# A change to a kernel

A Trainium2 kernel in raw Bass. Each change is traced through the code before it is run; then its result is given, and at the end why.

## The inputs

From the reference program:

~~~python
D_MODEL = 1024
BATCH = 1
SEQ = 2048
DEPTH = 1
DEC_BATCH = 1
DEC_SEQ = 64
PAST_LEN = 128
CHUNK = 64
ATTN_HEADS = 4
ATTN_HEAD_DIM = D_MODEL // 16
D_ATTN_QK = ATTN_HEADS * 2 * ATTN_HEAD_DIM
D_ATTN = ATTN_HEADS * 2 * ATTN_HEAD_DIM
REC_HEADS = 4
REC_KEY_DIM = D_MODEL // 8
REC_VAL_DIM = D_MODEL // 8
D_REC_K = REC_HEADS * REC_KEY_DIM
D_REC = REC_HEADS * REC_VAL_DIM
D_MIX = D_ATTN + D_REC
SPLIT_SIZES = (D_ATTN_QK, D_ATTN_QK, D_ATTN, D_ATTN, D_REC_K, D_REC_K, D_REC, D_REC)
PROJ_WIDTH = 2 * D_ATTN_QK + 2 * D_ATTN + 2 * D_REC_K + 2 * D_REC
Q_BLOCK = 128
EPS = 1e-6
ATTN_SCALE = ATTN_HEAD_DIM ** -0.5
kernel_name = 'hybrid_diffattn_hgrn2_streaming'
_drawn_inputs = setup_inputs
def setup_inputs(seed: int = 0) -> dict:
    key = jax.random.key(seed)
    ks = jax.random.split(key, 13)
    nrm = jax.random.normal
    f32 = jnp.float32
    return {
        'x_prompt': nrm(ks[0], (BATCH, SEQ, D_MODEL), f32),
        'x_sample': nrm(ks[1], (DEC_BATCH, DEC_SEQ, D_MODEL), f32),
        'cache_k': nrm(ks[2], (DEPTH, DEC_BATCH, PAST_LEN, ATTN_HEADS, 2 * ATTN_HEAD_DIM), f32),
        'cache_v': nrm(ks[3], (DEPTH, DEC_BATCH, PAST_LEN, ATTN_HEADS, 2 * ATTN_HEAD_DIM), f32),
        'state_h': 0.5 * nrm(ks[4], (DEPTH, DEC_BATCH, REC_HEADS, REC_KEY_DIM, REC_VAL_DIM), f32),
        'norm_g': 1.0 + 0.02 * nrm(ks[5], (DEPTH, D_MODEL), f32),
        'w_in': nrm(ks[6], (DEPTH, D_MODEL, PROJ_WIDTH), f32) * D_MODEL ** -0.5,
        'lambda_qk': 0.1 * nrm(ks[7], (DEPTH, 4, ATTN_HEAD_DIM), f32),
        'subln_g': 1.0 + 0.02 * nrm(ks[8], (DEPTH, 2 * ATTN_HEAD_DIM), f32),
        'rec_lb': 0.1 * nrm(ks[9], (DEPTH + 1, D_REC_K), f32),
        'rec_norm_g': 1.0 + 0.02 * nrm(ks[10], (DEPTH, REC_VAL_DIM), f32),
        'w_out': nrm(ks[11], (DEPTH, D_MIX, D_MODEL), f32) * D_MIX ** -0.5,
        'final_g': 1.0 + 0.02 * nrm(ks[12], (D_MODEL,), f32),
    }
def setup_inputs(seed=0):
    import zlib
    import numpy as np
    out = dict(_drawn_inputs(seed))
    spreads = {}
    factors = {}
    for name, (base, spread) in spreads.items():
        noise = np.random.default_rng([zlib.crc32(name.encode()), seed]).standard_normal(out[name].shape)
        drawn = base * np.exp(spread * noise) if base else spread * noise
        out[name] = jnp.asarray(drawn.astype(out[name].dtype))
    for name, factor in factors.items():
        out[name] = (out[name] * factor).astype(out[name].dtype)
    return out
~~~

## The kernel

This version passes the check below. Parts that the changes do not touch are left out, as marked.

~~~python
from contextlib import ExitStack
import numpy as np
import concourse.bass as bass
from concourse import mybir
P = 128
D_MODEL = 1024
SEQ = 2048
DEC = 64
PAST = 128
HEADS = 4
HD = 64
VD = 128
CHUNK = 64
KT = D_MODEL // P
PT = SEQ // P
NT = PT + 1
SAMPLE = NT - 1
SLOTS = NT + 1
CACHE_SLOT = PT
# ... lines 20 to 22 left out
NX = NS + 2
EPS = 1e-6
SCALE = HD ** -0.5
LAM_INIT = 0.2
MASKED = -1e30
# ... lines 28 to 34 left out
def chunks_of(t):
    k0, n = keys_of(t)
    return [(k0 + c, min(512, n - c), c) for c in range(0, n, 512)]
def blocks_of(t, c):
    k0, w, _ = chunks_of(t)[c]
    return [(b, (k0 + b) // P, min(P, w - b)) for b in range(0, w, P)]
def lo_of(kt):
    if kt in LO_POOL:
        return "w_lo_pool", LO_POOL.index(kt) + 1
    return "w_lo_vec", kt + 1 - sum(j < kt for j in LO_POOL)
NCH = sum(len(chunks_of(t)) for t in range(NT))
T_USES = NCH + 3 * NT
QK_USES = 2 * NCH + 2 * NT
XRING = 3
RAWRING = 4
LO_POOL = (3, 6)
LO_PER = dict(w_lo_vec=KT - len(LO_POOL), w_lo_pool=len(LO_POOL))
EVEN, ODD = (NT + 1) // 2, NT // 2
PAIRS = PT // 2
def build(nc, x_prompt, x_sample, cache_k, cache_v, state_h, norm_g, w_in, lambda_qk, subln_g, rec_lb,
          rec_norm_g, w_out, final_g, y_prompt, y_sample, new_k_prompt, new_v_prompt, new_h_prompt,
          new_k_sample, new_v_sample, new_h_sample):
    f32, f32r, i32 = mybir.dt.float32, mybir.dt.float32r, mybir.dt.int32
    ALU, ACT, AX = mybir.AluOpType, mybir.ActivationFunctionType, mybir.AxisListType
    ctx = ExitStack()
    with ctx:
# ... lines 61 to 68 left out
        xs = nc.dram_tensor("xs", [NT, P, 2 * KT * P], f32).ap()
        mix = nc.dram_tensor("mix", [NT, P, 2, HEADS, VD], f32).ap()
        w_hi = sb("w_hi", [P, KT, 1024], f32r)
        w_lo = sb("w_lo", [P, KT, 1024], f32r)
        w_raw = sb("w_raw", [P, RAWRING, 1024])
        xr = sb("xr", [P, XRING, 2, KT, P], f32r)
        kp = sb("kp", [P, 2, SLOTS * P], f32r)
        vv = sb("vv", [P, SLOTS, VD])
        scores = sb("scores", [P, 2, SEQ])
        bias = sb("bias", [P, SEQ])
        at = sb("at", [P, 2, 512])
# ... lines 80 to 92 left out
        dd = sb("dd", [P, NX, P])
        xx = sb("xx", [P, NX, P])
# ... lines 95 to 105 left out
        junk_rows = (at[:, :, :].rearrange("p a c -> p (a c)"),
                     dd[:, 0:8, :].rearrange("p a c -> p (a c)"))
        x_raw = (w_raw[:, 0, :], w_raw[:, 3, :])
        x_norm, x_gain = w_raw[:, 1, :], w_raw[:, 2, :]
        w_raw0 = ([scores[:, m, 1024 * a:1024 * a + 1024] for m in range(2) for a in range(2)]
                  + [vv[:, 8 * a:8 * a + 8, :].rearrange("p k c -> p (k c)") for a in range(2)]
                  + [bias[:, 1024 * a:1024 * a + 1024] for a in range(2)])
        def raw_piece(weights, kt):
            return w_raw0[kt] if isinstance(weights, int) and weights == 0 else w_raw[:, kt % RAWRING, :]
        gains = kq[:, :, :, :].rearrange("p a n c -> p (a n c)")[:, 0:D_MODEL]
        heads_in = bias[:, :].rearrange("p (a c) -> p a c", a=2)
        rows_in = scores[:, 1, :].rearrange("p (a c) -> p a c", a=2)
        xn = vv[:, 0:2 * KT, :].rearrange("p (a k) c -> p a (k c)", a=2)
        kc = sb("kc", [P, P])
# ... lines 120 to 126 stand in the diff
        lb = sb("lb", [P, HEADS])
        oml = sb("oml", [P, HEADS])
        lbh = sb("lbh", [P, 2])
        lam = sb("lam", [P, 6])
        half = sb("half", [P, 2])
        ssq = sb("ssq", [P, 2])
# ... lines 133 to 143 left out
        pab = ps("pab")
# ... lines 145 to 147 left out
        PER = dict(
            w_hi_ready=KT, w_freed=KT - 1, proj_b=NT, proj_done=NT, a_evac=NT, b_evac=NT, qk_split=NT,
            nat_b=NT, pb_free=NT, z_ready=NT, gates=NT, rect_t=NT, q_t=NT, k_t=NT,
            t_evac=T_USES, qk_done=2 * NCH, kscore_done=NT, qk_free=QK_USES, neg_max=NT, prob_ready=NT,
            combined=NCH, at_t=NCH, pv_done=NT, cum_ready=NT, dist_ready=NT, decay_ready=NT, k_decayed=NT,
            q_decayed=NT, kd_t=NT, kd_evac=NT, rec_acc=NT, rec_out=NT, sumsq=NT, rs_ready=NT, fin_done=NT,
# ... lines 154 to 156 left out
        PRIME = dict(qk_split=1, pb_free=1, fin_done=1, qk_free=2, t_evac=2, gates=1,
                     k_out0=16, k_out1=16, v_out=16, mix_out0=16, mix_out1=16, h_out=16,
                     fo_mm=2, fo_add=2, y_out0=16, y_out1=16)
        PRIMED_BY = dict(gpsimd=("gates", "k_out0", "k_out1", "v_out", "mix_out0", "mix_out1", "h_out",
                                 "y_out0", "y_out1"),
                         vector=("qk_split", "pb_free", "fin_done", "qk_free", "fo_add"),
                         scalar=("t_evac",), tensor=("fo_mm",))
        assert sorted(PRIME) == sorted(sum(PRIMED_BY.values(), ()))
        S = {name: ctx.enter_context(nc.semaphore(name)) for name in list(PER) + [
            "x_in0", "x_in1", "gains_in", "const_in", "raw_in0", "raw_in1", "raw_in2", "raw_in3", "raw_in4", "raw_in5", "raw_in6", "raw_in7", "xs_out0",
            "xs_out1", "xs_out2", "xr_in0", "xr_in1", "xr_in2", "y_out0", "y_out1", "mixin0", "mixin1", "rowsin0", "rowsin1",
            "x_sq", "x_rs", "x_rs_mean", "x_rows", "x_t", "x_hi", "x_lo", "fo_rs_mean",
            "masks_ready", "table_ready", "lam_dots", "lb_shifted", "setup_exp", "vec_setup", "pool_setup",
            "apart", "fo_t", "fo_hi", "fo_lo", "fo_mm", "fo_add", "fo_sq", "fo_rs", "fo_y"]}
        def need(eng, h, name, n):
            eng.wait_ge(S[name], h * PER[name] + (PRIME.get(name, 0) + n))
# ... lines 173 to 181 left out
        for t in range(NT + 1):
            if t > 0:
                for c in range(len(chunks_of(t - 1))):
                    for m in range(2):
                        qk_use["qk", t - 1, c, m] = len(qk_use)
                        qk_index[t - 1, c, m] = len(qk_index)
                for part in range(2):
                    qk_use["rec", t - 1, part] = len(qk_use)
            if t < NT:
                t_use["rec", t] = len(t_use)
            if t > 0:
                for c in range(len(chunks_of(t - 1))):
                    t_use["at", t - 1, c] = len(t_use)
# ... lines 195 to 205 left out
        def _(sp):
            def raw_load(weights, kt):
                place = raw_piece(weights, kt)
                if weights is None:
                    sp.dma_start(place, w_out[0, kt * P:(kt + 1) * P, :]).then_inc(S[f"raw_in{kt}"], 16)
                else:
                    rows = w_in[0, kt * P:(kt + 1) * P, :].rearrange("p (g h c) -> p g h c", g=8, h=HEADS)
# ... lines 213 to 223 left out
            def xs_store(t):
                sp.wait_ge(S["x_lo"], t + 1)
                sp.dma_start(xs[t], xr[:, t % XRING].rearrange("p a k c -> p (a k c)").bitcast(f32)
                             ).then_inc(S[f"xs_out{t % XRING}"], 16)
            def x_load(t):
                slot = t % XRING
                sp.dma_start(xr[:, slot].rearrange("p a k c -> p (a k c)").bitcast(f32), xs[t]
                             ).then_inc(S[f"xr_in{slot}"], 16)
# ... lines 232 to 236 left out
            for kt in range(2, KT):
                raw_load(0, kt)
            with nc.allow_non_contiguous_dma(reason="small constants"):
# ... lines 240 to 244 left out
                for r in range(2):
                    sp.dma_start(lbr[:, r, :], rec_lb[r].rearrange("(h d) -> d h", h=HEADS)
                                 ).then_inc(S["const_in"], 16)
            def mix_store(h, t):
                need(sp, h, "fin_done", t + 1)
# ... lines 250 to 255 left out
            def load_heads(i, par):
                if not (isinstance(i, int) and i == 0):
# ... lines 258 to 262 left out
            def head(h, last):
                def one_head(ap):
                    return ap[:, bass.ds(h, 1), :].rearrange("t o d -> t (o d)")
                first = isinstance(h, int) and h == 0
                following = None if last else h + 1
                def raw_ahead(kt):
                    name, n = lo_of(RAWRING + kt)
# ... lines 270 to 272 left out
                def ahead_load(h, done, t):
                    assert (done - 1) % XRING == t
                    if first:
                        sp.wait_ge(S[f"xs_out{t}"], 16 * XR_PER[t])
                    need(sp, h, "proj_done", done)
                    apart(sp)
                    x_load(t)
                for t in range(NT):
                    if first:
# ... lines 282 to 287 left out
                    elif 1 <= t and t + 2 < NT:
                        need(sp, h, "proj_done", t)
                        apart(sp)
                        x_load(t + 2)
                    if t == 1:
                        if first:
                            need(sp, h, "proj_done", 1)
# ... lines 295 to 298 left out
                    if t == (SAMPLE if first else 2):
                        if first:
# ... lines 301 to 303 left out
                    if not last and t >= NT - 2:
# ... lines 305 to 311 left out
                    if 0 < t < SAMPLE:
                        mix_store(h, t - 1)
                for kt in range(RAWRING, KT):
                    name, n = lo_of(kt - RAWRING)
# ... lines 316 to 318 left out
                if not last:
                    ahead_load(h, NT, 1)
                mix_store(h, SAMPLE - 1)
                if last:
# ... lines 323 to 330 left out
                mix_store(h, SAMPLE)
# ... lines 332 to 338 left out
            with sp.Fori(1, HEADS - 1) as h:
                head(h, False)
            head(HEADS - 1, True)
            need(sp, HEADS - 1, "mix_out0", 16 * EVEN)
# ... lines 343 to 375 left out
            need(sp, HEADS - 1, "k_out0", 16 * EVEN)
            apart(sp)
            need(sp, HEADS - 1, "k_out1", 16 * ODD)
            apart(sp)
        @block.tensor
        def _(pe):
            mm, tr = nc.tensor.matmul, nc.tensor.transpose
            pe.wait_ge(S["masks_ready"], 1)
            prime(pe, "tensor")
            def x_transposes(t):
                pe.wait_ge(S["x_rows"], t + 1)
                if t >= 2:
                    need(pe, 0, "t_evac", t_use["k", t - 2] + 1)
                if t > 0:
                    pe.wait_ge(S["x_lo"], t)
                for kt in range(KT):
                    last = tr(tb[:, kt // 4, P * (kt % 4):P * (kt % 4) + P], x_norm[:, P * kt:P * kt + P],
                              ident[:, :])
                last.then_inc(S["x_t"], 1)
            x_transposes(0)
            def project(h, t, first):
                units = qk_units(t - 1) if t > 0 else []
                slot = t % XRING
                if first:
                    pe.wait_ge(S["x_hi"], t + 1)
# ... lines 401 to 432 stand in the diff
                need(pe, h, "q_decayed", t + 1)
                for part, blocks in enumerate((range(1, 5), range(5, NS))):
                    u = qk_use["rec", t, part]
                    need(pe, h, "qk_free", u - 1)
                    for j, b in enumerate(blocks):
                        q = NS - 2 if b == 1 else b - 2
                        last = mm(qkb[:, u % 2, P * j:P * j + P], kl[:, b, :], ql[:, q, :], start=True, stop=True)
                last.then_inc(S["kscore_done"], 1)
                need(pe, h, "fin_done", t)
                apart(pe)
                tr(oar[0:n, 1, 256:384], kl[:, 0, 0:n], ident[:, :]).then_inc(S["kd_t"], 1)
            def rec_output(h, t):
# ... lines 445 to 449 left out
                if t == SAMPLE:
                    need(pe, h, "cache_in", 48)
                s_in = state if t < PT else state_s
                mm(oar[:, 1, 0:P], st[:, :], vr[:, t % 2, :], start=True, stop=False)
                mm(oar[:, 1, 0:P], ql[:, NS - 1, :], s_in[:, :], start=False, stop=True)
                mm(oar[:, 1, P:2 * P], kd[0:n, :], vr[0:n, t % 2, :], start=True, stop=True
                   ).then_inc(S["rec_out"], 1)
            def attend(h, t, first):
                if t == SAMPLE:
                    need(pe, h, "cache_in", 48)
                need(pe, h, "fin_done", t)
                chunks = chunks_of(t)
                if first and t + 2 < NT:
                    pe.wait_ge(S["x_lo"], t + 3)
                def transposes(c):
                    u = t_use["at", t, c]
# ... lines 466 to 469 left out
                    for b, _, n in blocks_of(t, c):
                        last = tr(tb[0:n, u % 2, b:b + P], scores[:, 0, chunks[c][2] + b:chunks[c][2] + b + n],
                                  ident[:, :])
                    last.then_inc(S["at_t"], 1)
                def values(c):
                    u = t_use["at", t, c]
                    need(pe, h, "t_evac", u + 1)
                    blocks = blocks_of(t, c)
                    for j, (b, slot, n) in enumerate(blocks):
                        last = mm(oar[:, 0, 0:VD], at[0:n, u % 2, b:b + P], vv[0:n, slot, :],
                                  start=(c == 0 and j == 0), stop=(c == len(chunks) - 1 and j == len(blocks) - 1))
                    return last
                transposes(0)
                for c in range(len(chunks)):
                    if c + 1 < len(chunks):
                        transposes(c + 1)
                    last = values(c)
                last.then_inc(S["pv_done"], 1)
            def transpose_recurrence(h, t, first):
                if first and t + 1 < NT:
                    pe.wait_ge(S["x_lo"], t + 2)
                u = t_use["rec", t]
                need(pe, h, "t_evac", u - 1)
                need(pe, h, "nat_b", t + 1)
                tr(tb[:, u % 2, 0:P], nb[:, 0, :], ident[:, :])
                tr(tb[:, u % 2, P:2 * P], rc[:, 1, :], ident[:, :])
                tr(tb[:, u % 2, 2 * P:3 * P], nb[:, 1, :], ident[:, :]).then_inc(S["rect_t"], 1)
            def transpose_qk(h, t):
                u = t_use["q", t]
                need(pe, h, "t_evac", u - 1)
                need(pe, h, "qk_split", t + 1)
                for j in range(4):
                    last = tr(tb[:, u % 2, P * j:P * j + P], qn[:, j, :].bitcast(f32), ident[:, :])
                last.then_inc(S["q_t"], 1)
                u = t_use["k", t]
                need(pe, h, "t_evac", u - 1)
                if t == SAMPLE:
                    need(pe, h, "cache_split", 1)
                    for j in range(4):
                        last = tr(tb[:, u % 2, P * j:P * j + P], qn[:, (6, 4, 7, 5)[j], :].bitcast(f32), ident[:, :])
                else:
                    for j in range(2):
                        last = tr(tb[:, u % 2, P * j:P * j + P], qn[:, 4 + j, :].bitcast(f32), ident[:, :])
                last.then_inc(S["k_t"], 1)
            def qk_units(t):
                return [(c, m) for c in range(len(chunks_of(t))) for m in range(2)]
            def qk(h, t, c, m):
                if c == 0:
                    need(pe, h, "t_evac", t_use["k", t] + 1)
                k0, w, _ = chunks_of(t)[c]
                u = qk_use["qk", t, c, m]
                need(pe, h, "qk_free", u - 1)
                for part in range(2):
                    last = mm(qkb[:, u % 2, 0:w], q2[:, m, part, :], kp[:, m, k0:k0 + w],
                              start=(part == 0), stop=(part == 1))
                last.then_inc(S["qk_done"], 1)
            def head(h, first):
                for t in range(NT + 1):
                    if t < NT:
                        project(h, t, first)
                    else:
                        for c, m in qk_units(t - 1):
                            qk(h, t - 1, c, m)
# ... lines 533 to 540 stand in the diff
                        transpose_qk(h, t)
            head(0, True)
            with pe.Fori(1, HEADS) as h:
# ... lines 544 to 552 stand in the diff
                              heads_in[:, par, P * kt:P * kt + P], ident[:, :])
                last.then_inc(S["fo_t"], 1)
            def epi_project(i, par):
                pe.wait_ge(S["fo_lo"], 2 * i + (par + 1))
                past(pe, "fo_add", 2 * i + (par - 1))
                bank = (pab, qkb)[par]
                for kt in range(KT):
                    for part in range(2):
                        x = xr[:, par, part, kt, :]
                        for w in ((w_hi, w_lo) if part == 0 else (w_hi,)):
                            for b in range(2):
                                last = mm(bank[:, b, :], x, w[:, kt, 512 * b:512 * b + 512],
# ... lines 565 to 571 stand in the diff
            need(pe, HEADS, "w_lo_vec", LO_PER["w_lo_vec"])
            need(pe, HEADS, "w_lo_pool", LO_PER["w_lo_pool"])
            epi_transposes(0, 0)
            with pe.Fori(0, PAIRS) as i:
                epi_transposes(i, 1)
                epi_project(i, 0)
# ... lines 578 to 581 left out
        def _(act):
            F = nc.scalar.activation
            prime(act, "scalar")
            nc.scalar.preload_act_table_set("natural_log_exp_and_others")
            def x_square(t):
# ... lines 587 to 589 left out
                F(x_norm, x_raw[t % 2], ACT.Square, accum_out=tsq[:, 0:1]).then_inc(S["x_sq"], 1)
            def x_high(t):
# ... lines 592 to 594 left out
                F(xr[:, t % XRING, 0], tb[:, :, :], ACT.Copy).then_inc(S["x_hi"], 1)
            def split_weights(h, pieces):
                first = isinstance(h, int) and h < 0
                for kt in pieces:
                    if not first:
                        if kt < KT - 1:
                            need(act, h, "w_freed", kt + 1)
                        else:
                            need(act, h, "proj_done", NT)
                    act.wait_ge(S[f"raw_in{kt}"], (h + 1) * 16 + 16)
                    F(w_hi[:, kt, :], raw_piece(h + 1, kt), ACT.Copy).then_inc(S["w_hi_ready"], 1)
            x_square(0)
            x_high(0)
            split_weights(-1, range(2))
            x_square(1)
            split_weights(-1, range(2, KT))
# ... lines 611 to 617 left out
                need(act, h, "kd_t", t + 1)
                F(kd[0:n, :], oar[0:n, 1, 256:384], ACT.Copy).then_inc(S["kd_evac"], 1)
            def attention_columns(h, t):
                need(act, h, "proj_done", t + 1)
                pa = pab[:, 0, :]
                q_out = qn[:, 0:4, :].rearrange("p (m a) (d e) -> p m a d e", m=2, d=2)[:, :, 0]
# ... lines 624 to 629 stand in the diff
                    need(act, h, "v_out", 0)
                F(vv[:, slot_of(t), :], pa[:, 2 * P:3 * P], ACT.Copy)
                F(zz[:, 0, :], pa[:, 3 * P:4 * P], ACT.Copy)
                F(ez[:, 0, :], pa[:, 3 * P:4 * P], ACT.Exp, scale=-1.0).then_inc(S["a_evac"], 1)
            def recurrence_columns(h, t):
                need(act, h, "proj_b", t + 1)
                pb = pab[:, 1, :]
                F(fb[:, :, :].rearrange("p g c -> p (g c)"), pb[:, 0:2 * P], ACT.Exp, scale=-1.0)
                F(vr[:, t % 2, :], pb[:, 2 * P:3 * P], ACT.Copy)
# ... lines 639 to 646 stand in the diff
                    w = P * len(blocks_of(t, c))
                    need(act, h, "at_t", at_index[t, c] + 1)
                    F(at[:, u % 2, 0:w], tb[:, u % 2, 0:w], ACT.Copy).then_inc(S["t_evac"], 1)
            def sum_squares(h, t):
                need(act, h, "rec_out", t + 1)
                need(act, h, "pv_done", t + 1)
                F(junk[:, 0:P], oar[:, 0, 0:P], ACT.Square, scale=rsum[:, 0:1], accum_out=ssq[:, 0:1])
                F(junk[:, P:2 * P], oar[:, 1, 0:P], ACT.Square, accum_out=ssq[:, 1:2]).then_inc(S["sumsq"], 1)
            def copy_recurrence(h, t):
                u = t_use["rec", t]
                need(act, h, "rect_t", t + 1)
                F(lf[:, :], tb[:, u % 2, P:2 * P], ACT.Ln, scale=lbh[:, 1:2], bias=lbh[:, 0:1])
                F(qt[:, :], tb[:, u % 2, 0:P], ACT.Copy)
                F(kt_[:, :], tb[:, u % 2, 2 * P:3 * P], ACT.Copy, scale=lbh[:, 1:2]).then_inc(S["t_evac"], 1)
            def copy_qk(h, t):
# ... lines 662 to 667 left out
                first, w = (slot_of(t) * P, P) if t < PT else (CACHE_SLOT * P, 2 * P)
                F(kp[:, :, first:first + w], tb[:, u % 2, 0:2 * w].rearrange("p (m c) -> p m c", m=2), ACT.Copy
                  ).then_inc(S["t_evac"], 1)
            def softmax_exp(h, t):
                n = keys_of(t)[1]
                need(act, h, "neg_max", t + 1)
                for m in range(2):
                    last = F(scores[:, m, 0:n], scores[:, m, 0:n], ACT.Exp, bias=nmx[:, m:m + 1], scale=SCALE,
                             accum_out=sums[:, m:m + 1])
                last.then_inc(S["prob_ready"], 1)
            def decay_exp(h, t):
# ... lines 679 to 682 left out
                F(xx[:, :, :], dd[:, :, :], ACT.Exp).then_inc(S["decay_ready"], 1)
            def head(h, first):
                for t in range(NT + 1):
# ... lines 686 to 689 left out
                    if first and t + 2 < NT:
                        x_square(t + 2)
                    if t > SAMPLE:
                        split_weights(h, range(4, 5))
                    if t > 0:
                        copy_decayed_keys(h, t - 1)
# ... lines 696 to 707 stand in the diff
                    if t < NT:
                        copy_qk(h, t)
                        decay_exp(h, t)
                    if first and t + 2 < NT:
                        x_high(t + 2)
            head(0, True)
            with act.Fori(1, HEADS) as h:
                head(h, False)
            def epi_hi(i, par):
                act.wait_ge(S["fo_t"], 2 * i + (par + 1))
                past(act, "fo_mm", 2 * i + (par - 1))
                F(xr[:, par, 0], tb[:, :, :], ACT.Copy).then_inc(S["fo_hi"], 1)
# ... lines 720 to 731 left out
        def _(dve):
            v = nc.vector
            tt, stt, ts = v.tensor_tensor, v.scalar_tensor_tensor, v.tensor_scalar
            prime(dve, "vector")
            setup = [0]
            def setup_link(ins):
                setup[0] += 1
                ins.then_inc(S["vec_setup"], 1)
                dve.wait_ge(S["vec_setup"], setup[0])
            def x_normalise(t):
                dve.wait_ge(S["x_rs"], t + 1)
                stt(x_norm, x_raw[t % 2], trs[:, 0:1], x_gain, ALU.mult, ALU.mult).then_inc(S["x_rows"], 1)
            def x_low(t):
                dve.wait_ge(S["x_hi"], t + 1)
                tt(xr[:, t % XRING, 1].rearrange("p k c -> p (k c)"), tb[:, :, :].rearrange("p b c -> p (b c)"),
                   xr[:, t % XRING, 0].rearrange("p k c -> p (k c)").bitcast(f32), ALU.subtract
                   ).then_inc(S["x_lo"], 1)
            def split_weights(h, pieces):
                for kt in pieces:
                    if kt not in LO_POOL:
                        need(dve, h + 1, "w_hi_ready", kt + 1)
                        tt(w_lo[:, kt, :], raw_piece(h + 1, kt), w_hi[:, kt, :].bitcast(f32), ALU.subtract
                           ).then_inc(S["w_lo_vec"], 1)
# ... lines 755 to 757 left out
            x_low(0)
            split_weights(-1, range(3))
            x_normalise(1)
            split_weights(-1, range(3, KT))
            dve.wait_ge(S["const_in"], 80)
            for j in range(2):
                v.tensor_tensor_reduce(out=nb[:, j, 0:HD], in0=lamv[:, 2 * j, :], in1=lamv[:, 2 * j + 1, :], scale=1.0,
                                       scalar=0.0, op0=ALU.mult, op1=ALU.add, accum_out=lam[:, j:j + 1]
                                       ).then_inc(S["lam_dots"], 1)
            setup_link(tt(lb[:, :], lbr[:, 0, :], lbr[:, 1, :], ALU.max))
            for r in range(2):
                tt(lbw[:, r, :], lbr[:, r, :], lb[:, :], ALU.subtract).then_inc(S["lb_shifted"], 1)
            dve.wait_ge(S["setup_exp"], 2)
            setup_link(tt(lam[:, 4:5], lam[:, 3:4], lam[:, 2:3], ALU.subtract))
            setup_link(v.tensor_scalar_add(lam[:, 5:6], lam[:, 4:5], -LAM_INIT))
            setup_link(tt(lb[:, :], lbw[:, 2, :], lbw[:, 3, :], ALU.add))
            setup_link(v.reciprocal(oml[:, :], lb[:, :]))
# ... lines 775 to 793 stand in the diff
                need(dve, h, "h_out", 0)
                v.memset(state[:, :], 0.0)
                v.tensor_copy(lbh[:, 0:1], lb[:, bass.ds(h, 1)])
                v.tensor_copy(lbh[:, 1:2], oml[:, bass.ds(h, 1)]).then_inc(S["head_set"], 1)
            def sum_scores(h, t):
                need(dve, h, "kscore_done", t + 1)
                for part, (a, b) in enumerate(((0, 4), (4, NS - 1))):
                    u = qk_use["rec", t, part]
                    tt(masked[:, a:b, :], qkb[:, u % 2, 0:P * (b - a)].rearrange("p (l c) -> p l c", c=P),
                       causal[:, a:b, :], ALU.mult).then_inc(S["qk_free"], 1)
# ... lines 804 to 806 left out
            def attention_columns(h, t):
                need(dve, h, "a_evac", t + 1)
                pa = pab[:, 0, :]
                q_blocks = qn[:, 0:4, :].rearrange("p (m a) (d e) -> p m a d e", m=2, d=2)
                q_in = pa[:, 0:P].rearrange("p (m e) -> p m e", m=2).unsqueeze(2).to_broadcast([P, 2, 2, HD])
                tt(q_blocks[:, :, 1], q_in, q_blocks[:, :, 0].bitcast(f32), ALU.subtract)
                tt(qn[:, 4:6, HD:P], pa[:, P:2 * P].rearrange("p (m e) -> p m e", m=2),
                   qn[:, 4:6, 0:HD].bitcast(f32), ALU.subtract).then_inc(S["qk_split"], 1)
                if t == SAMPLE:
                    need(dve, h, "cache_in", 48)
                    k_in = kc[:, :].rearrange("p (m e) -> p m e", m=2)
                    link(h, v.tensor_copy(qn[:, 6:8, 0:HD], k_in))
                    tt(qn[:, 6:8, HD:P], k_in, qn[:, 6:8, 0:HD].bitcast(f32), ALU.subtract
                       ).then_inc(S["cache_split"], 1)
            def recurrence_columns(h, t):
# ... lines 822 to 825 left out
                tt(nb[:, 0, :], pab[:, 1, 0:P], rc[:, 0, :], ALU.mult).then_inc(S["pb_free"], 1)
                stt(nb[:, 1, :], fb[:, 1, :], FMAX, rc[:, 1, :], ALU.min, ALU.mult).then_inc(S["nat_b"], 1)
# ... lines 828 to 830 left out
            def finish(h, t):
# ... lines 832 to 834 left out
                stt(mx[:, t % 2, 0, :], oar[:, 0, 0:P], rsa[:, 0:1], gate[:, t % 2, 0, :], ALU.mult, ALU.mult)
                s = state if t < PT else state_s
                stt(s[:, :], s[:, :], total[:, t % 2:t % 2 + 1], oar[:, 1, P:2 * P], ALU.mult, ALU.add)
                stt(mx[:, t % 2, 1, :], oar[:, 1, 0:P], rs[:, 1:2], gate[:, t % 2, 1, :], ALU.mult, ALU.mult
                    ).then_inc(S["fin_done"], 1)
            def accumulate_decay(h, t):
                need(dve, h, "t_evac", t_use["rec", t] + 1)
                v.tensor_tensor_scan(dd[:, NX - 1, :], ones[:, :], lf[:, :], 0.0, ALU.mult, ALU.add
                                     ).then_inc(S["cum_ready"], 1)
            def biased_scores(h, t):
                chunks = chunks_of(t)
                zero = SEQ - P - P * (t if t < PT else 1)
                for c, (_, w, off) in enumerate(chunks):
                    for m in range(2):
                        u = qk_use["qk", t, c, m]
# ... lines 850 to 853 left out
                        v.tensor_tensor_reduce(
                            out=scores[:, m, off:off + w], in0=qkb[:, u % 2, 0:w],
                            in1=bias[:, zero + off:zero + off + w], scale=1.0,
                            scalar=(mxs[:, m, c - 1:c] if c else -3e38), op0=ALU.add, op1=ALU.max,
                            accum_out=mxs[:, m, c:c + 1]).then_inc(S["qk_free"], 1)
                    if c == 0 and len(chunks) > 1 and t > 0:
# ... lines 860 to 863 left out
                ts(nmx[:, :], mxs[:, :, len(chunks) - 1], -SCALE, None, ALU.mult).then_inc(S["neg_max"], 1)
                if len(chunks) == 1:
# ... lines 866 to 868 left out
            def combine(h, t):
                need(dve, h, "prob_ready", t + 1)
                link(h, v.reciprocal(rsum[:, :], sums[:, :]))
                link(h, stt(cneg[:, :], sums[:, 0:1], rsum[:, 1:2], lam[:, 5:6], ALU.mult, ALU.mult))
                for _, w, off in chunks_of(t):
                    stt(scores[:, 0, off:off + w], scores[:, 1, off:off + w], cneg[:, 0:1], scores[:, 0, off:off + w],
                        ALU.mult, ALU.add).then_inc(S["combined"], 1)
            def apply_decay(h, t):
                at_last = P - 1 if t < PT else DEC - 1
                need(dve, h, "decay_ready", t + 1)
                v.tensor_copy(total[:, t % 2:t % 2 + 1], xx[:, NX - 1, at_last:at_last + 1])
                tt(kl[:, :, :], kt_[:, :].unsqueeze(1).to_broadcast([P, NS, P]), xx[:, 0:NS, :], ALU.mult
                   ).then_inc(S["k_decayed"], 1)
            def head(h, first):
                chain[0] = 0
                head_start(h)
                for t in range(NT + 1):
                    if t == NT:
                        combine(h, t - 1)
                    if t > SAMPLE:
                        split_weights(h, range(4, 5))
                    if t < NT:
                        recurrence_columns(h, t)
                    if t > 0:
# ... lines 893 to 904 stand in the diff
                        biased_scores(h, t)
                    else:
                        finish(h, t - 1)
                    if first and t + 2 < NT:
                        x_low(t + 2)
            head(0, True)
            with dve.Fori(1, HEADS) as h:
                head(h, False)
            assert chain[0] == PER["vec_chain"], chain[0]
            def epi_lo(i, par):
                dve.wait_ge(S["fo_hi"], 2 * i + (par + 1))
                tt(xr[:, par, 1].rearrange("p k c -> p (k c)"), tb[:, :, :].rearrange("p b c -> p (b c)"),
                   xr[:, par, 0].rearrange("p k c -> p (k c)").bitcast(f32), ALU.subtract
                   ).then_inc(S["fo_lo"], 1)
            def epi_add(i, par):
                dve.wait_ge(S[f"rowsin{par}"], 16 * i + 16)
                apart(dve)
                dve.wait_ge(S["fo_mm"], 2 * i + (par + 1 + PRIME["fo_mm"]))
                rows = rows_in[:, par, :]
                tt(rows, (pab, qkb)[par][:, :, :].rearrange("p b c -> p (b c)"), rows, ALU.add
                   ).then_inc(S["fo_add"], 1)
            def epi_normalise(i, par):
                dve.wait_ge(S["fo_rs"], 2 * i + (par + 1))
# ... lines 928 to 935 stand in the diff
                epi_normalise(i, 0)
                epi_lo(i + 1, 0)
                epi_add(i, 1)
                epi_normalise(i, 1)
            epi_add(PAIRS, 0)
            epi_normalise(PAIRS, 0)
        @block.gpsimd
        def _(pool):
# ... lines 944 to 946 left out
            def setup_link(ins):
                setup[0] += 1
                ins.then_inc(S["pool_setup"], 1)
                pool.wait_ge(S["pool_setup"], setup[0])
            g.memset(half[:, :], -0.5)
            g.memset(ident[:, :], 0.0)
            setup_link(g.memset(causal[:, :, :], 1.0))
            g.affine_select(out=ident[:, :], in_=ident[:, :], compare_op=ALU.not_equal, fill=1.0, base=0,
                            pattern=[[-1, P]], channel_multiplier=1).then_inc(S["masks_ready"], 1)
            def row_scale(ready, signal, n, par):
                pool.wait_ge(S[ready], n)
                apart(pool)
                g.tensor_scalar(tms[:, par:par + 1], tsq[:, par:par + 1], 1.0 / D_MODEL, EPS, ALU.mult, ALU.add
                                ).then_inc(S[signal + "_mean"], 1)
                pool.wait_ge(S[signal + "_mean"], n)
                g.tensor_tensor(trs[:, par:par + 1], tms[:, par:par + 1], half[:, 0:1], ALU.pow
                                ).then_inc(S[signal], 1)
            def split_weights(h, pieces):
                for kt in pieces:
                    need(pool, h + 1, "w_hi_ready", kt + 1)
# ... lines 967 to 977 stand in the diff
            for j, size in enumerate((BASE,) + tuple(2 * s for s in HALVES)):
                nblk = P // size
                out = causal[:, j, :].rearrange("p (b r) -> p b r", b=nblk)
                setup_link(keep(out, [[-size, nblk], [0, size]], 0, 1))
                if j == 0:
                    setup_link(keep(out, [[size, nblk], [1, size]], 0, -1))
                else:
                    setup_link(keep(out, [[size, nblk], [0, size]], size // 2 - 1, -1))
                    setup_link(keep(out, [[0, nblk], [1, size]], -(size // 2), 0))
# ... lines 987 to 991 left out
            def gates(h, t):
                need(pool, h, "z_ready", t + 1)
                link(h, g.tensor_tensor(zz[:, :, :], zz[:, :, :], ez[:, :, :], ALU.mult))
                g.tensor_tensor(gate[:, t % 2, :, :], zz[:, :, :], gains2[:, :, :], ALU.mult).then_inc(S["gates"], 1)
            def apply_decay(h, t):
                need(pool, h, "decay_ready", t + 1)
                g.tensor_tensor(ql[:, :, :], qt[:, :].unsqueeze(1).to_broadcast([P, NS, P]), xx[:, NX - NS:NX, :],
                                ALU.mult).then_inc(S["q_decayed"], 1)
            def head_scales(h, t):
                need(pool, h, "sumsq", t + 1)
                apart(pool)
                link(h, g.tensor_scalar(ms[:, :], ssq[:, :], 1.0 / VD, EPS, ALU.mult, ALU.add))
                link(h, g.tensor_tensor(rs[:, :], ms[:, :], half[:, :], ALU.pow))
                g.tensor_tensor(rsa[:, :], rs[:, 0:1], rsum[:, 0:1], ALU.mult).then_inc(S["rs_ready"], 1)
            def exponents(h, t):
                n = P if t < PT else DEC
                need(pool, h, "cum_ready", t + 1)
                cum = dd[:, NX - 1, :]
                sub = ALU.subtract
                for j, s in enumerate(HALVES):
                    c = cum.rearrange("p (b a r) -> p b a r", a=2, r=s)
                    o = dd[:, 2 + j, :].rearrange("p (b a r) -> p b a r", a=2, r=s)
# ... lines 1014 to 1018 left out
                g.tensor_tensor(dd[:, 1, :].rearrange("p (b r) -> p b r", r=BASE), ref, c, sub)
                g.tensor_tensor(dd[:, NX - 2, :].rearrange("p (b r) -> p b r", r=BASE), c, ref, sub)
                g.tensor_tensor(dd[:, 0, 0:n], cum[:, n - 1:n].to_broadcast([P, n]), cum[:, 0:n], sub
                                ).then_inc(S["dist_ready"], 1)
            def head(h, first):
                chain[0] = 0
                for t in range(NT + 1):
                    if first and t + 2 < NT:
                        row_scale("x_sq", "x_rs", t + 3, 0)
                    if t < NT:
                        exponents(h, t)
                    if t >= SAMPLE:
                        split_weights(h, LO_POOL[:1] if t == SAMPLE else LO_POOL[1:])
# ... lines 1032 to 1037 left out
            with pool.Fori(1, HEADS) as h:
                head(h, False)
            assert chain[0] == PER["pool_chain"]
            with pool.Fori(0, PAIRS) as i:
                for par in range(2):
                    row_scale("fo_sq", "fo_rs", 2 * i + (par + 1), par)
            row_scale("fo_sq", "fo_rs", NT, 0)
_INS = ["x_prompt", "x_sample", "cache_k", "cache_v", "state_h", "norm_g", "w_in", "lambda_qk", "subln_g", "rec_lb",
        "rec_norm_g", "w_out", "final_g"]
_OUTS = [(1, SEQ, D_MODEL), (1, DEC, D_MODEL), (1, 1, SEQ, HEADS, 2 * HD), (1, 1, SEQ, HEADS, VD),
         (1, 1, HEADS, VD, VD), (1, 1, DEC, HEADS, 2 * HD), (1, 1, DEC, HEADS, VD), (1, 1, HEADS, VD, VD)]
# ... lines 1049 to 1062 left out
~~~

## The check

Each version is built for the chip and then run in the instruction-level simulator with its race detector on. The run must end, and the outputs must be finite and agree with the reference within bounds. A version can fail by a data race, a semaphore race, a deadlock, NaN or inf, wrong values, a read of memory that it has not written, or a refusal by the build. The simulator fills memory that was never written with NaN and refuses most reads of bytes that still belong to an earlier tile.

## Change 1, to the kernel above

~~~diff
--- before.py
+++ after.py
@@ -120,7 +120,7 @@
         ident = sb("ident", [P, P])
         ones = sb("ones", [P, P])
         gains2 = sb("gains2", [P, 2, P])
-        tables = [a[:, 0:8, :].rearrange("p a c -> p (a c)").bitcast(i32) for a in (xx, dd)]
+        tables = (at[:, :, :].rearrange("p a c -> p (a c)").bitcast(i32), scores[:, 1, 1024:2048].bitcast(i32))
         lamv = masked[:, 0:2, :].rearrange("p a (b d) -> p (a b) d", b=2)
         lbr = sb("lbr", [P, 2, HEADS])
         lbw = sb("lbw", [P, 4, HEADS])
@@ -401,32 +401,42 @@
                     pe.wait_ge(S["x_lo"], t + 1)
                 else:
                     pe.wait_ge(S[f"xr_in{slot}"], (h - 1) * (16 * XR_PER[slot]) + 16 * (t // XRING + 1))
-                for b in (1, 0):
-                    need(pe, h, ("qk_split", "pb_free")[b], t)
-                    for kt in range(KT):
-                        if b == 0 and kt == 2 and t > 0:
-                            rec_scores(h, t - 1)
-                        if t == 0 and b == 1:
-                            name, n = lo_of(kt)
-                            need(pe, h, "w_hi_ready", kt + 1)
-                            need(pe, h, name, n)
-                        for part in range(2):
-                            x = xr[:, slot, part, kt, :]
-                            for w in ((w_hi, w_lo) if part == 0 else (w_hi,)):
-                                last = mm(pab[:, b, :], x, w[:, kt, 512 * b:512 * b + 512],
-                                          start=(kt == 0 and part == 0 and w is w_hi),
-                                          stop=(kt == KT - 1 and part == 1))
-                        if t == SAMPLE and b == 0 and kt < KT - 1:
-                            last.then_inc(S["w_freed"], 1)
-                        if b == 1 and kt >= 1:
-                            if first and kt == (2 if t > 0 else KT - 1) and t < NT - 1:
-                                x_transposes(t + 1)
-                            for c, m in units[kt - 1:kt]:
-                                qk(h, t - 1, c, m)
-                        if b == 0 and kt == 0:
-                            for c, m in units[KT - 1:]:
-                                qk(h, t - 1, c, m)
-                    last.then_inc(S[("proj_done", "proj_b")[b]], 1)
+                steps = [(b, kt) for b in (1, 0) for kt in range(KT)]
+                if t == 0:
+                    steps = [(b, kt) for kt in range(KT) for b in (1, 0)]
+                for b, kt in steps:
+                    if kt == 0:
+                        need(pe, h, ("qk_split", "pb_free")[b], t)
+                    if b == 0 and kt == 6 and t > 0:
+                        transpose_recurrence(h, t, first)
+                    if b == 0 and kt == 2 and t > 0:
+                        rec_scores(h, t - 1)
+                    if t == 0 and b == 1:
+                        name, n = lo_of(kt)
+                        need(pe, h, "w_hi_ready", kt + 1)
+                        need(pe, h, name, n)
+                    for part in range(2):
+                        x = xr[:, slot, part, kt, :]
+                        for w in ((w_hi, w_lo) if part == 0 else (w_hi,)):
+                            last = mm(pab[:, b, :], x, w[:, kt, 512 * b:512 * b + 512],
+                                      start=(kt == 0 and part == 0 and w is w_hi),
+                                      stop=(kt == KT - 1 and part == 1))
+                    if t == SAMPLE and b == 0 and kt < KT - 1:
+                        last.then_inc(S["w_freed"], 1)
+                    if b == 1 and kt >= 1:
+                        if first and kt == 2 and 0 < t < NT - 1:
+                            x_transposes(t + 1)
+                        for c, m in units[kt - 1:kt]:
+                            qk(h, t - 1, c, m)
+                    if b == 0 and kt == 0:
+                        for c, m in units[KT - 1:]:
+                            qk(h, t - 1, c, m)
+                    if kt == KT - 1:
+                        last.then_inc(S[("proj_done", "proj_b")[b]], 1)
+                        if first and t == 0 and b == 0:
+                            x_transposes(1)
+                if t == 0:
+                    transpose_recurrence(h, t, first)
             def rec_scores(h, t):
                 n = P if t < PT else DEC
                 need(pe, h, "k_decayed", t + 1)
@@ -533,8 +543,6 @@
                         rec_scores(h, t - 1)
                     if t > 0:
                         rec_output(h, t - 1)
-                    if t < NT:
-                        transpose_recurrence(h, t, first)
                     if t > 0:
                         attend(h, t - 1, first)
                     if t < NT:
@@ -544,9 +552,7 @@
                 head(h, False)
             def epi_transposes(i, par):
                 pe.wait_ge(S[f"mixin{par}"], 16 * i + 16)
-                if isinstance(i, int) and i == 0 and par == 0:
-                    pass
-                else:
+                if not (isinstance(i, int) and i == 0 and par == 0):
                     pe.wait_ge(S["fo_lo"], 2 * i + par)
                 for kt in range(KT):
                     last = tr(tb[:, kt // 4, P * (kt % 4):P * (kt % 4) + P],
@@ -565,7 +571,6 @@
                                           start=(kt == 0 and part == 0 and w is w_hi),
                                           stop=(kt == KT - 1 and part == 1))
                 last.then_inc(S["fo_mm"], 1)
-            need(pe, HEADS - 1, "fin_done", NT)
             need(pe, HEADS - 1, "t_evac", T_USES)
             need(pe, HEADS - 1, "qk_free", QK_USES)
             need(pe, HEADS, "w_hi_ready", KT)
@@ -624,6 +629,8 @@
                 q_in = pa[:, 0:P].rearrange("p (m e) -> p m e", m=2).unsqueeze(2).to_broadcast([P, 2, 2, HD])
                 F(q_out, q_in, ACT.Copy)
                 F(qn[:, 4:6, 0:HD], pa[:, P:2 * P].rearrange("p (m e) -> p m e", m=2), ACT.Copy)
+                if t > 0:
+                    copy_weights(h, t - 1, (0,))
                 need(act, h, f"k_out{t % 2}", 16 * (t // 2))
                 F(kn[:, t % 2, :], pa[:, P:2 * P], ACT.Copy)
                 if t == 0:
@@ -639,8 +646,8 @@
                 need(act, h, "gates", t)
                 F(zz[:, 1, :], pb[:, 3 * P:4 * P], ACT.Copy)
                 F(ez[:, 1, :], pb[:, 3 * P:4 * P], ACT.Exp, scale=-1.0).then_inc(S["b_evac"], 1)
-            def copy_weights(h, t):
-                for c in range(len(chunks_of(t))):
+            def copy_weights(h, t, chunks):
+                for c in chunks:
                     if t == SAMPLE - 1:
                         split_weights(h, (c,))
                     u = t_use["at", t, c]
@@ -696,12 +703,12 @@
                     if t > SAMPLE:
                         split_weights(h, range(5, 6))
                     if t < NT:
-                        attention_columns(h, t)
                         if t == 0:
                             need(act, h, "head_set", 1)
                         copy_recurrence(h, t)
+                        attention_columns(h, t)
                     if t > 0:
-                        copy_weights(h, t - 1)
+                        copy_weights(h, t - 1, range(int(t < NT), len(chunks_of(t - 1))))
                         if t > SAMPLE:
                             split_weights(h, range(6, KT))
                         sum_squares(h, t - 1)
@@ -775,19 +782,19 @@
             setup_link(tt(lb[:, :], lbw[:, 2, :], oml[:, :], ALU.mult))
             setup_link(tt(oml[:, :], lbw[:, 3, :], oml[:, :], ALU.mult))
             setup_link(ts(gains2[:, 0, :], gains2[:, 0, :], 1.0 - LAM_INIT, None, ALU.mult))
-            x_low(1)
-            dve.wait_ge(S["w_lo_pool"], len(LO_POOL))
-            for part in range(2):
-                dve.wait_ge(S["table_ready"], part + 1)
-                last = v.tensor_copy(bias[:, 1024 * part:1024 * part + 1024], tables[part])
-            setup_link(last)
-            setup_link(stt(bias[:, :], bias[:, :], -1.0, bias[:, :], ALU.mult, ALU.min))
-            v.memset(bias[0:CHUNK, SEQ - CHUNK:SEQ], MASKED).then_inc(S["vec_setup"], 1)
             chain = [0]
             def link(h, ins):
                 chain[0] += 1
                 ins.then_inc(S["vec_chain"], 1)
                 need(dve, h, "vec_chain", chain[0])
+            def make_bias():
+                dve.wait_ge(S["w_lo_pool"], len(LO_POOL))
+                for part in range(2):
+                    dve.wait_ge(S["table_ready"], part + 1)
+                    last = v.tensor_copy(bias[:, 1024 * part:1024 * part + 1024], tables[part])
+                setup_link(last)
+                setup_link(stt(bias[:, :], bias[:, :], -1.0, bias[:, :], ALU.mult, ALU.min))
+                v.memset(bias[0:CHUNK, SEQ - CHUNK:SEQ], MASKED).then_inc(S["vec_setup"], 1)
             def head_start(h):
                 if not (isinstance(h, int) and h == 0):
                     ts(bias[:, :], bias[:, :], 0.25, None, ALU.mult)
@@ -893,12 +900,17 @@
                         sum_scores(h, t - 1)
                     if 0 < t < NT:
                         combine(h, t - 1)
+                    if first and t == 0:
+                        x_low(1)
+                    if t < NT:
+                        accumulate_decay(h, t)
                     if first and t + 2 < NT:
                         x_normalise(t + 2)
                     if t < NT:
                         attention_columns(h, t)
-                        accumulate_decay(h, t)
                         gate_sigmoids(h, t)
+                    if first and t == 0:
+                        make_bias()
                     if t >= SAMPLE:
                         split_weights(h, range(4) if t == SAMPLE else range(5, KT))
                     if t < NT:
@@ -928,8 +940,8 @@
                 past(dve, f"y_out{par}", 16 * i)
                 stt(xn[:, par, :], rows_in[:, par, :], trs[:, par:par + 1], gains[:, :],
                     ALU.mult, ALU.mult).then_inc(S["fo_y"], 1)
+            epi_lo(0, 0)
             dve.wait_ge(S["gains_in"], 32)
-            epi_lo(0, 0)
             with dve.Fori(0, PAIRS) as i:
                 epi_lo(i, 1)
                 epi_add(i, 0)
@@ -967,11 +979,11 @@
                     g.tensor_tensor(w_lo[:, kt, :], raw_piece(h + 1, kt), w_hi[:, kt, :].bitcast(f32), ALU.subtract
                                     ).then_inc(S["w_lo_pool"], 1)
             row_scale("x_sq", "x_rs", 1, 0)
+            row_scale("x_sq", "x_rs", 2, 0)
+            split_weights(-1, LO_POOL)
             for part in range(2):
                 g.iota(tables[part], pattern=[[-2, 1024]], base=2 * (SEQ - P - 1024 * part),
                        channel_multiplier=2).then_inc(S["table_ready"], 1)
-            row_scale("x_sq", "x_rs", 2, 0)
-            split_weights(-1, LO_POOL)
             def keep(out, pattern, base, step):
                 return g.affine_select(out=out, in_=out, compare_op=ALU.is_ge, fill=0.0, base=base,
                                        pattern=pattern, channel_multiplier=step)
~~~

### Trace

1. Hunks in order.
- `tables` moves from `xx`/`dd` to `at` and `scores[:, 1, 1024:2048]`.
- `project` runs one step list. At t=0 the two pab banks interleave per kt, and `x_transposes(1)` follows the last step. `transpose_recurrence` enters at b=0, kt=6, or after the steps for t=0.
- The head loop loses its `transpose_recurrence` call.
- `epi_transposes` has its condition rewritten, and PE's epilogue wait on `fin_done` goes.
- ACT: `copy_weights` takes a chunk list, chunk 0 moves inside `attention_columns`, and `copy_recurrence` goes before it.
- DVE: `x_low(1)` and the bias construction move into head 0, t=0, and `accumulate_decay` comes earlier.
- The epilogue swaps `epi_lo(0, 0)` with the `gains_in` wait.
- Pool: the iotas follow both `row_scale` calls and the weight split.

2. Does the iota overwrite weights still in use? `w_raw0` index 3 is m=1, a=1, that is `scores[:, 1, 1024:2048]`, exactly `tables[1]`. Piece 3 is read by ACT for w_hi and by Pool for w_lo (LO_POOL = (3, 6)). Pool's `split_weights(-1, LO_POOL)` waits `w_hi_ready` 4 and then 7, reads pieces 3 and 6, and only then issues the iotas. Each Q7 core takes its own 16 partitions in order, so the write follows the read on each core. Closed.

3. Who touches `at` before `make_bias` has read it? The first ACT write is `copy_weights(0, (0,))` at t=1, behind `at_t`. That follows `combined` from DVE's `combine(0)`, issued after `make_bias`. Closed. The i32 iota into SBUF and the converting copy keep their form.

4. Does `make_bias` overwrite weights in `bias`? Pieces 6 and 7 sit in its two halves. Pool's read of 6 is closed by `dve.wait_ge(S["w_lo_pool"], len(LO_POOL))`. Piece 7 was read by DVE itself, behind `w_hi_ready` 8.

5. Can t=0 of head 0 deadlock? PE finishes 16 steps, then `x_transposes(1)` needs `x_rows` 2 (setup) and `x_lo` 1. ACT's x_high(1) gives `x_hi` 2; its call is in lines left out, and either place before the head serves. ACT `recurrence_columns(0)` gives `b_evac`, and DVE `recurrence_columns(0)` gives `nat_b` 1. Then `x_low(1)` gives `x_lo` 2. PE `transpose_recurrence(0)` waits on those, and ACT `copy_recurrence(0)` gives `t_evac`. DVE `accumulate_decay(0)` proceeds, then x_normalise(2) on `x_rs` 3. Pool's row_scale for that is issued before `exponents(0)`. No cycle appears.

6. Middle trip, t=5. The b=1 pass ends with `proj_b`. At b=0, kt=2 `rec_scores(4)` waits `k_decayed`/`q_decayed`, and at kt=6 the recurrence transposes wait `nat_b` 6 and `x_lo` 7. DVE's x_low(6) ends iteration 4 and is fed by x_transposes(6) at b=1, kt=2. It is therefore not behind kt=6. The order of tb uses stays rec(5), at(4, ·), q, k on PE and in ACT's `t_evac` increments.

7. Does the early `copy_recurrence(t)` overwrite `qt`, `kt_` or `lf` while they are read? `rect_t` follows `rec_scores(t-1)` on PE, which waited on both decays of t-1. `nat_b(t)` follows the scan of t-1 on DVE. `dd` is safe for the earlier scan, because its `t_evac` comes from ACT after `decay_exp(t-1)`.

8. Chunk 0 inside `attention_columns(t)` waits `at_t`, which needs `combined(t-1)`. DVE's `combine(t-1)` is before its own `attention_columns(t)`, and PE reaches attend after `proj_done`. At t=16 `split_weights(h, (0,))` needs `w_freed` 1, posted before the `proj_done` already waited for, and `raw_in0`. SP's loads for that are partly left out. The printed `mix_store` inside the loop stops before SAMPLE, so no printed wait closes a cycle.

9. Last trip: `range(int(t < NT), ...)` at t=17 is the full range, so SAMPLE's chunks are all copied. For t=1, chunk 0 is done inside and `range(1, 1)` is empty. Counts of `t_evac` stay at T_USES.

10. Epilogue: the removed `fin_done` guarded `oar`, which the epilogue never writes. tb is covered by `t_evac`, qkb by `qk_free`, pab by the later chain. `epi_lo(0, 0)` uses no gains. Closed.

11. What orders the bias memset before its reader? `make_bias` ends with `v.memset(bias[0:CHUNK, SEQ - CHUNK:SEQ], MASKED).then_inc(S["vec_setup"], 1)`, with an increment and no wait. The next DVE work is `biased_scores(h, 0)`: the `t >= SAMPLE` split is skipped at t=0. There zero = 2048 - 128 = 1920 and w = 128, so the reduce reads bias[1920:2048]. Partitions 0 to 63, columns 1984 to 2047, are the memset's bytes.

12. Did a wait cover this before, and does it now? Formerly the memset preceded `attention_columns(0)` on DVE, so `qk_split` followed it. The chain `qk_split`, `k_t`, `t_evac`, `qk_done` brought the order back to DVE. Now `qk_split` is raised before `make_bias`. `gate_sigmoids` also precedes it, so the `qk_done` that biased_scores depends on says nothing about the memset.

13. Does queue order suffice? The Trainium skill's VectorE page states that the drain does not make a same-engine read-after-write safe, and that consecutive DVE ops were measured reading stale data without a semaphore. The code agrees: the `stt` on `bias` just above is wrapped in `setup_link` so that the memset waits for it. Lines 850 to 853, where a wait on `vec_setup` could stand, are left out; no printed line waits for the memset's increment.

14. Other effects of the move: the two linked bias steps keep the same `vec_setup` values, since setup[0] runs on in issue order. `chain` is untouched, so the vec_chain assertion holds.

15. Weighing: deadlock, aliasing of the tables and the tb order all close on printed lines. The one open place is the unwaited memset, directly followed by a reduce over its bytes, after the covering chain was moved away. Only an unseen wait or explicit drain could close it. The forecast is a data race on `bias` between two DVE instructions; a pass is possible if the left-out lines hold the wait.

Verdict before the run: it fails with a data race (chance of passing: 42 in 100).

### Result

The version failed with a data race.

~~~text
RaceCondition: Single-core race (core 0)
WRITE(scores) without proper synchronization with prior op READ(scores) which is Pool instruction #14, but this WRITE is only synchronized with Pool instructions through #12.
Prior Instruction I-11093 :  PL TensorTensor wait:S[w_hi_ready]>=4 out=[dt.float32r@w_lo_set+3072:[[8192, 128], [1, 1024]]] in=[dt.float32@scores_set+3072:[[4096, 128], [1, 1024]], dt.float32@w_hi_set+3072:[[8192, 128], [1, 1024]]] op=AluOpType.subtract  update:S[w_lo_pool]++1
Current Instruction I-11097 :  PL Iota out=[dt.int32@scores_set+3072:[[4096, 128], [1, 1024]]] pattern=[[-2, 1024]] base=1792 channel_multiplier=2  update:S[table_ready]++1
~~~

## Trying a fix

The message sets Pool's second Iota (base 1792 = 2 * (2048 - 128 - 1024)) against the earlier Pool TensorTensor waiting w_hi_ready >= 4, piece 3. Both use scores at offset 3072 = 2048 + 1024, because `w_raw0[3]` is `tables[1]`. The read is Pool instruction #14; the write is synchronized only through #12. The change moved the table there and issued the iotas straight after `split_weights(-1, LO_POOL)`, whose w_hi_ready waits order ACT, not Pool's subtract. Queue order alone is not accepted. A repair can make Pool wait for its own w_lo_pool increments, 2 in all, before the iotas, the first place where both reads are done. The same slip is printed in `make_bias`: its memset increments vec_setup without waiting, and `biased_scores(0)` reads those bytes next.

~~~diff
--- before.py
+++ after.py
@@ -795,5 +795,5 @@
                 setup_link(last)
                 setup_link(stt(bias[:, :], bias[:, :], -1.0, bias[:, :], ALU.mult, ALU.min))
-                v.memset(bias[0:CHUNK, SEQ - CHUNK:SEQ], MASKED).then_inc(S["vec_setup"], 1)
+                setup_link(v.memset(bias[0:CHUNK, SEQ - CHUNK:SEQ], MASKED))
             def head_start(h):
                 if not (isinstance(h, int) and h == 0):
@@ -982,4 +982,5 @@
             row_scale("x_sq", "x_rs", 2, 0)
             split_weights(-1, LO_POOL)
+            pool.wait_ge(S["w_lo_pool"], len(LO_POOL))
             for part in range(2):
                 g.iota(tables[part], pattern=[[-2, 1024]], base=2 * (SEQ - P - 1024 * part),
~~~

Pool's two subtracts each raise w_lo_pool once, so the wait for 2 completes before the iotas and needs nothing issued later. `setup_link` keeps the memset's single increment and adds a wait for that same count, so no total changes. The remaining risk is a left-out wait for the full vec_setup count on another engine before head 0, which the moved `make_bias` could turn into a deadlock, or another race hidden until now. A pass is more likely. Chance of passing: 73 in 100.

The patched version passed the check.

The run confirms that the Pool pair is ordered and that no other fault shows in this check; the patched version was not run on a chip. The wait cures the fault and keeps the change. It also holds back the first iota, which writes `at` and needed no wait. The count of 2 is not a must: only piece 3 shares bytes with an iota, so a wait for `w_lo_pool` 1 placed between the two subtracts would order that read too (not run). The memset hunk was not tested alone, so its need is not proven: "The same slip is printed" leaves aside lines 850 to 853, which could hold a wait.

## Why change 1 failed

The rule comes from the message: program order on Pool does not count as synchronization. In the base kernel the iotas wrote `xx` and `dd`, disjoint from every weight piece. For the chip, the Trainium skill's GPSIMD page says a core starts the next instruction once it finishes its share; both accesses cover 128 partitions from start 0, so harm there is unlikely (not run).

The trace in hindsight. The outcome was reached by a wrong cause. Step 2 found the exact overlap, then closed it: "so the write follows the read on each core. Closed." Its account of the cores stands, but the check requires the write to be ordered after the read's completion. Step 15 is therefore false in "The one open place is the unwaited memset", and in counting "aliasing of the tables" among the points that close on printed lines.

Steps 11 to 13 describe a wait missing from the printed lines, but whether lines left out supply it stays open: the failing run stopped on the Pool pair, and the patched version added both waits at once. Steps 5 and 8 rested partly on left-out lines, and so did step 3, since the users of `junk_rows`, which aliases `at`, are not printed.

To carry over. When a scratch buffer is moved onto memory that the same Pool queue has just read, look for a wait before the overwriting instruction that can pass only after the read has completed, such as one on the reader's own completion semaphore. Queue order did not satisfy the race detector here, even where each core covers the same partitions.
